# A change to a kernel

A Trainium2 kernel in Tile. Each change is traced through the code before it is run; then its result is given, and at the end why.

## The inputs

From the reference program:

~~~python
D_MODEL = 1024
BATCH = 1
SEQ = 2048
DEPTH = 2
DEC_BATCH = 1
DEC_SEQ = 512
PAST_LEN = 128
HEAD_DIM = 64
N_HEADS = D_MODEL // HEAD_DIM
N_KV_HEADS = N_HEADS // 4
GROUP = N_HEADS // N_KV_HEADS
ATTN_WIDTH = N_HEADS * HEAD_DIM
KV_WIDTH = N_KV_HEADS * HEAD_DIM
ATTN_IN_WIDTH = 2 * ATTN_WIDTH + 2 * KV_WIDTH
WINDOW = 128
BLOCK = 128
NUM_BUCKETS = 32
MAX_DISTANCE = 128
N_FGROUPS = 4
FGROUP_CH = D_MODEL // N_FGROUPS
FOURIER_WIDTH = D_MODEL
RMS_EPS = 1e-6
N_MIXERS = 2
N_ATTN_LAYERS = (DEPTH + 1) // 2
N_FOURIER_LAYERS = DEPTH // 2
kernel_name = "hybrid_window_gqa_fnet_encoder"
_drawn_inputs = setup_inputs
def setup_inputs(seed: int = 0) -> dict:
    key = jax.random.key(seed)
    ks = jax.random.split(key, 12)
    f32 = jnp.float32
    return {
        "x_prompt": jax.random.normal(ks[0], (BATCH, SEQ, D_MODEL), f32),
        "x_sample": jax.random.normal(ks[1], (DEC_BATCH, DEC_SEQ, D_MODEL), f32),
        "rel_bias": 0.5 * jax.random.normal(ks[2], (NUM_BUCKETS, N_HEADS), f32),
        "attn_norm": 1.0 + 0.02 * jax.random.normal(ks[3], (N_ATTN_LAYERS, D_MODEL), f32),
        "attn_w_in": jax.random.normal(ks[4], (N_ATTN_LAYERS, D_MODEL, ATTN_IN_WIDTH), f32) * D_MODEL ** -0.5,
        "attn_w_out": jax.random.normal(ks[5], (N_ATTN_LAYERS, ATTN_WIDTH, D_MODEL), f32) * ATTN_WIDTH ** -0.5,
        "attn_sink": 0.5 * jax.random.normal(ks[6], (N_ATTN_LAYERS, N_HEADS), f32),
        "fourier_norm": 1.0 + 0.02 * jax.random.normal(ks[7], (N_FOURIER_LAYERS, D_MODEL), f32),
        "fourier_w_gate": jax.random.normal(ks[8], (N_FOURIER_LAYERS, D_MODEL, FOURIER_WIDTH), f32) * D_MODEL ** -0.5,
        "fourier_w_out": jax.random.normal(ks[9], (N_FOURIER_LAYERS, FOURIER_WIDTH, D_MODEL), f32) * FOURIER_WIDTH ** -0.5,
        "final_norm": 1.0 + 0.02 * jax.random.normal(ks[10], (D_MODEL,), f32),
    }
def setup_inputs(seed=0):
    import zlib
    import numpy as np
    out = dict(_drawn_inputs(seed))
    spreads = {}
    factors = {'attn_norm': 8.0, 'attn_sink': 8.0, 'fourier_norm': 36.032, 'final_norm': 8.532}
    for name, (base, spread) in spreads.items():
        noise = np.random.default_rng([zlib.crc32(name.encode()), seed]).standard_normal(out[name].shape)
        drawn = base * np.exp(spread * noise) if base else spread * noise
        out[name] = __import__('jax').numpy.asarray(drawn.astype(out[name].dtype))
    for name, factor in factors.items():
        out[name] = (out[name] * factor).astype(out[name].dtype)
    return out
~~~

## The kernel

This version passes the check below.

~~~python
import math
from contextlib import ExitStack
import concourse.bass as bass
from concourse import mybir
from concourse.masks import make_identity
from concourse._compat import with_exitstack
F32 = mybir.dt.float32
F32R = mybir.dt.float32r
BF16 = mybir.dt.bfloat16
I32 = mybir.dt.int32
AF = mybir.ActivationFunctionType
ALU = mybir.AluOpType
PSUM = bass.MemoryType.PSUM
ISSUE = mybir.DependencyInfo(mybir.DependencyClass.NoSync, mybir.DependencyReason.DATA)
DRAM = bass.MemoryType.DRAM
P = 128
D = 1024
SEQ = 2048
DEC = 512
T = SEQ + DEC
KD = D // P
NH = 16
HD = 64
EPS = 1e-6
WARM = 12
LAG = 3
AVLAG = 2
BIG = 1.0e30
LINE = 512
LATE = (0, 8, 9, 10, 11, 12)
CH = 512
CHUNKS = [(2048, SEQ, T), (0, 0, SEQ), (512, 0, SEQ), (1024, 0, SEQ), (1536, 0, SEQ)]
def f32(ap):
    return ap.bitcast(F32)
@with_exitstack
def encoder(
    ctx, tc, x, xT, w_in, w_out, rel_bias, sink, g0, onehot, w_gate, w_fout, g1, gf, chan, tabs, mirror, y_prompt, y_sample
):
    nc = tc.nc
    PE, ACT, DVE, POOL, SP = nc.tensor, nc.scalar, nc.vector, nc.gpsimd, nc.sync
    cpool = ctx.enter_context(tc.tile_pool(name="cpool", bufs=1))
    main = ctx.enter_context(tc.tile_pool(name="main", bufs=1))
    wstack = ctx.enter_context(ExitStack())
    wp = wstack.enter_context(tc.tile_pool(name="wp", bufs=1, side="right"))
    dram = ctx.enter_context(tc.tile_pool(name="dram", bufs=1, space=DRAM))
    psum = ctx.enter_context(tc.tile_pool(name="psum", bufs=6, space=PSUM))
    ident = cpool.tile([P, P], F32, name="ident")
    make_identity(nc, ident)
    ones = cpool.tile([P, P], F32, name="ones")
    DVE.memset(ones, 1.0)
    mhalf = cpool.tile([P, 8], F32, name="mhalf")
    POOL.memset(mhalf, -0.5)
    g0s = cpool.tile([P, KD], F32, name="g0s")
    SP.dma_start(g0s, g0.rearrange("(k p) -> p k", p=P))
    x1d = dram.tile([T, D], F32, name="x1d")
    s2d = [dram.tile([n, D], F32, name=f"s2d{i}") for i, n in enumerate((SEQ, DEC))]
    odd = dram.tile([4, 2, P, D], F32, name="odd")
    gsd = dram.tile([4, P, D], F32, name="gsd")
    wsd = [dram.tile([P, 2, D], F32R, name=f"wsd{i}") for i in range(28)]
    def bank(name):
        return psum.tile([P, 512], F32, tag="bank", name=name)
    def inv_rms(ss, n, name):
        inv = main.tile([P, 8], F32, tag="inv", bufs=2, name=name)
        DVE.tensor_scalar(inv[:, :n], ss[:, :n], 1.0 / D, EPS, ALU.mult, ALU.add)
        POOL.tensor_tensor(inv[:, :n], inv[:, :n], mhalf[:, :n], ALU.pow)
        return inv
    def matmul3(out, a, b, start, stop, w=None):
        PE.matmul(out, a[0], b[0], start=start, stop=False)
        PE.matmul(out, a[0], b[1], start=False, stop=False)
        PE.matmul(out, a[1], b[0], start=False, stop=stop)
    def load_w(c, n, name, lo_engine=None, late=None):
        w = wp.tile([P, 2, D], F32R, align_bytes=LINE, tag="w", bufs=4, name=f"w{name}")
        if c:
            SP.dma_start(f32(w), f32(wsd[n]))
            return w[:, 0], w[:, 1]
        w32 = stage[late is not None or n > 19 or n in (6, 7, 18, 19)](f"w32{name}")
        load = SP.dma_start(w32, w_in[n] if n < 20 else w_out[(n - 20) // 4, (n - 20) % 4])
        if late:
            after(load, late)
        ACT.copy(w[:, 0], w32)
        if lo_engine is None:
            for i in range(4):
                cs = slice(i * 256, i * 256 + 256)
                POOL.tensor_tensor(w[:, 1, cs], w32[:, cs], f32(w[:, 0, cs]), ALU.subtract)
        else:
            lo_engine.tensor_tensor(w[:, 1], w32, f32(w[:, 0]), ALU.subtract)
        if late or n not in LATE:
            (SP if lo_engine else POOL).dma_start(f32(wsd[n]), f32(w))
        return w[:, 0], w[:, 1]
    stage = []
    def after(ins, anchor):
        if anchor is not None:
            tc.add_manual_dep(ins.ins, anchor.ins.name, ISSUE, reason="issue order")
    def attention_phase():
        with ExitStack() as es:
            ap = es.enter_context(tc.tile_pool(name="attn", bufs=1))
            spsum = es.enter_context(tc.tile_pool(name="spsum", bufs=1, space=PSUM))
            stage.append(lambda name: wp.tile([P, D], F32, align_bytes=LINE, tag="uT", bufs=8, name=name))
            stage.append(lambda name: ap.tile([P, D], F32, tag="x", bufs=3, name=name))
            def stats(c):
                tok, lo_t, hi_t = CHUNKS[c]
                nt = min(640, hi_t - tok) // P
                ss = main.tile([P, 8], F32, tag="ss", bufs=2, name=f"ss{c}")
                def one(i):
                    xt = ap.tile([P, D], F32, tag="x", bufs=3, name=f"xs{c}_{i}")
                    after(SP.dma_start(xt, x[tok + i * P : tok + (i + 1) * P, :]), last_exp[0])
                    sq = ACT.activation(xt, xt, AF.Square, accum_out=ss[:, i : i + 1])
                    after(sq, last_exp[0])
                return [lambda i=i: one(i) for i in range(nt)] + [lambda: inv_rms(ss, nt, f"inv{c}")]
            def spread(c, inv):
                tok, lo_t, hi_t = CHUNKS[c]
                nt = min(640, hi_t - tok) // P
                invb = ap.tile([P, 640], F32, tag="invb", name=f"invb{c}")
                for i0 in range(0, nt, 4):
                    m = min(4, nt - i0)
                    ps = bank(f"ib{c}_{i0}")
                    dg = ap.tile([P, 4, P], F32, tag="tmp", bufs=2, name=f"dg{c}_{i0}")
                    DVE.tensor_tensor(
                        dg[:, :m], ident.unsqueeze(1).to_broadcast([P, m, P]),
                        inv[:, i0 : i0 + m].unsqueeze(2).to_broadcast([P, m, P]), ALU.mult,
                    )
                    PE.matmul(ps[:, : m * P], ones, dg[:, :m].rearrange("p i q -> p (i q)"), start=True, stop=True)
                    ACT.copy(invb[:, i0 * P : (i0 + m) * P], ps[:, : m * P])
                return invb
            def make_h(c, invb):
                tok, lo_t, hi_t = CHUNKS[c]
                n = min(640, hi_t - tok)
                hs, halo = [], []
                for k in range(KD):
                    if invb is None:
                        if k % 2 == 0:
                            xk2 = wp.tile([P, 2, CH], F32, align_bytes=LINE, tag="uT", bufs=8, name=f"xk{c}_{k}")
                        xk = xk2[:, k % 2]
                    else:
                        xk = ap.tile([P, 640], F32, tag="xk", bufs=2, name=f"xk{c}_{k}")
                    SP.dma_start(xk[:, :n], xT[k * P : (k + 1) * P, tok : tok + n])
                    if invb is not None:
                        after(POOL.tensor_tensor(xk[:, :n], xk[:, :n], invb[:, :n], ALU.mult), last_evac[0])
                    h = main.tile([P, 2, CH], F32R, align_bytes=LINE, tag="hT", bufs=8, name=f"h{c}_{k}")
                    gk = g0s[:, k : k + 1]
                    ACT.activation(h[:, 0, :], xk[:, :CH], AF.Copy, scale=gk)
                    DVE.scalar_tensor_tensor(h[:, 1, :], xk[:, :CH], gk, f32(h[:, 0, :]), ALU.mult, ALU.subtract)
                    hs.append((h[:, 0], h[:, 1]))
                    if n > CH:
                        if k % 4 == 0:
                            hl = wp.tile([P, 4, 2, P], F32R, align_bytes=LINE, tag="uT", bufs=8, name=f"hl{c}_{k}")
                        ACT.activation(hl[:, k % 4, 0], xk[:, CH:], AF.Copy, scale=gk)
                        DVE.scalar_tensor_tensor(
                            hl[:, k % 4, 1], xk[:, CH:], gk, f32(hl[:, k % 4, 0]), ALU.mult, ALU.subtract
                        )
                        halo.append((hl[:, k % 4, 0], hl[:, k % 4, 1]))
                return hs, halo
            idle = ap.tile([P, 512], BF16, tag="s", bufs=2, name="idle")
            DVE.memset(idle, 0.0)
            ps = bank("idle")
            for i in range(WARM):
                PE.matmul(ps, idle[:, :P], idle, start=True, stop=True)
            early = [load_w(0, 8, "k0_0", DVE)]
            hs, halo = make_h(0, None)
            early.append(load_w(0, 9, "k0_1", DVE))
            def bias_rows():
                rowd = dram.tile([NH, 512], F32, name="rowd")
                rb = ap.tile([33, NH], F32, tag="tmp", bufs=2, name="rb")
                DVE.memset(rb[32:33], 1.0)
                SP.dma_start(rb[:32], rel_bias)
                oh = ap.tile([33, 512], F32, tag="s", bufs=2, name="oh")
                SP.dma_start(oh, onehot)
                bp = bank("bp")
                PE.matmul(bp[:NH], rb, oh, start=True, stop=True)
                brow = ap.tile([NH, 512], F32, tag="tmp", bufs=2, name="brow")
                DVE.tensor_copy(brow, bp[:NH])
                SP.dma_start(rowd, brow)
                sk = ap.tile([P, NH], F32, tag="sk", name="sk")
                SP.dma_start(sk, bass.AP(sink.tensor, sink.offset, [[0, P], [1, NH]]))
                DVE.tensor_scalar(sk, sk, -1.0, None, ALU.mult)
                return rowd, sk
            spt = []
            for i in range(2):
                s = spsum.tile([P, 512], F32, name=f"spt{i}")
                DVE.memset(s, 0.0)
                spt.append(s)
            kall = ap.tile([P, 4, 2, 768], F32R, align_bytes=LINE, name="kwin")
            kwin = [kall[:, g] for g in range(4)]
            vblk = {}
            nS = [0]
            last_exp, last_evac = [None], [None]
            def scaled(ps, invb, name):
                if invb is not None:
                    DVE.tensor_tensor(ps, ps, invb[:, :CH], ALU.mult)
                return ps
            def kv_proj(c, hs, halo, norms=None, early=None):
                tok, lo_t, hi_t = CHUNKS[c]
                first = tok == lo_t
                own0 = 0 if first else P
                n = CH - own0
                if not first:
                    for g in range(4):
                        DVE.tensor_copy(kwin[g][:, :, 0:256], f32(kwin[g][:, :, 512:768]))
                inv = invb = None
                def evac_k(t, ps, n, wc):
                    ps = scaled(ps, invb, f"k{t}")
                    for j in range(2):
                        kw = kwin[2 * t + j]
                        sp = ps[j * 64 : j * 64 + 64, :n]
                        cs = slice(wc, wc + n)
                        for rows in (slice(0, 64), slice(64, 128)):
                            ACT.copy(kw[rows, 0, cs], sp)
                            DVE.tensor_tensor(kw[rows, 1, cs], sp, f32(kw[rows, 0, cs]), ALU.subtract)
                wk = early or [load_w(c, 8 + t, f"k{c}_{t}", DVE) for t in range(2)]
                def wslice(w, k, c0, n):
                    hi, lo = w[k // 4]
                    ks = slice((k % 4) * 256 + c0, (k % 4) * 256 + c0 + n)
                    return hi[:, ks], lo[:, ks]
                def cols(h, c0, n):
                    return h[0][:, c0 : c0 + n], h[1][:, c0 : c0 + n]
                kps = [bank(f"kp{c}_{t}")[:, :n] for t in range(2)]
                for k in range(KD):
                    for t in range(2):
                        matmul3(kps[t], wslice(wk, k, t * P, P), cols(hs[k], own0, n), k == 0, k == KD - 1)
                if halo:
                    ps = bank(f"kh{c}")[:, :256]
                    for k in range(KD):
                        matmul3(ps, halo[k], wslice(wk, k, 0, 256), k == 0, k == KD - 1)
                    kh = ap.tile([P, 256], F32, tag="tmp", bufs=2, name=f"kh{c}")
                    ACT.copy(kh, ps)
                wv = []
                if norms is not None:
                    wv.append(load_w(c, 10, f"v{c}_0", DVE))
                    inv = norms()
                else:
                    for t in range(2):
                        evac_k(t, kps[t], n, own0 + P)
                wv += [load_w(c, 10 + t, f"v{c}_{t}", DVE) for t in range(len(wv), 2)]
                blocks = [(hs, own0 + i * P, (tok + own0) // P + i) for i in range(n // P)]
                if halo:
                    blocks.append((halo, 0, tok // P + 4))
                for i0 in range(0, len(blocks), 4):
                    group = blocks[i0 : i0 + 4]
                    ps = [bank(f"vp{c}_{i0}_{i}")[:, :256] for i in range(len(group))]
                    for k in range(KD):
                        for i, (src, c0, b) in enumerate(group):
                            matmul3(ps[i], cols(src[k], c0, P), wslice(wv, k, 0, 256), k == 0, k == KD - 1)
                    for i, (src, c0, b) in enumerate(group):
                        v = ap.tile([P, 4, 2, HD], F32R, align_bytes=LINE, tag="v", bufs=6, name=f"v{c}_{b}")
                        vp = ps[i].rearrange("p (g d) -> p g d", g=4)
                        sc = 0.5
                        if inv is not None:
                            sc = ap.tile([P, 1], F32, tag="vsc", bufs=2, name=f"vsc{c}_{b}")
                            DVE.tensor_scalar(sc, inv[:, i : i + 1], 0.5, None, ALU.mult)
                        ACT.activation(v[:, :, 0, :], vp, AF.Copy, scale=sc)
                        DVE.scalar_tensor_tensor(v[:, :, 1, :], vp, sc, f32(v[:, :, 0, :]), ALU.mult, ALU.subtract)
                        vblk[b] = v
                if norms is not None:
                    invb = spread(c, inv)
                    for t in range(2):
                        evac_k(t, kps[t], n, own0 + P)
                if halo:
                    pt = bank(f"kht{c}")[:, :256]
                    for t in range(2):
                        PE.transpose(pt[:, t * P : t * P + P], kh[:, t * P : t * P + P], ident)
                        evac_k(t, pt[:, t * P : t * P + P], P, CH + P)
                return invb
            def qg_proj(c, p, hs, res, invb=None):
                steps = []
                st = {}
                def load():
                    st["q"] = load_w(c, p, f"q{c}_{p}", None if p else DVE)
                    st["g"] = load_w(c, 12 + p, f"g{c}_{p}", None if p else DVE)
                def mm(which, k):
                    if k == 0:
                        st["ps" + which] = bank(f"{which}p{c}_{p}")
                    ks = slice(k * P, (k + 1) * P)
                    w = st[which]
                    matmul3(st["ps" + which], (w[0][:, ks], w[1][:, ks]), hs[k], k == 0, k == KD - 1)
                def evac_q():
                    ps = scaled(st["psq"], invb, f"q{p}")
                    qab = ap.tile([P, 2, CH], F32R, align_bytes=LINE, tag="qab", bufs=2, name=f"qab{c}_{p}")
                    qa, qb = qab[:, 0], qab[:, 1]
                    ACT.activation(qa[0:64], ps[0:64], AF.Copy, scale=-0.125)
                    DVE.scalar_tensor_tensor(qa[64:128], ps[0:64], -0.125, f32(qa[0:64]), ALU.mult, ALU.subtract)
                    ACT.activation(qb[64:128], ps[64:128], AF.Copy, scale=-0.125)
                    DVE.scalar_tensor_tensor(qb[0:64], ps[64:128], -0.125, f32(qb[64:128]), ALU.mult, ALU.subtract)
                    res["q"] = (qa, qb)
                def evac_g():
                    ps = scaled(st["psg"], invb, f"g{p}")
                    th = ap.tile([P, CH], F32, tag="tmp", bufs=2, name=f"th{c}_{p}")
                    ACT.activation(th, ps, AF.Tanh, scale=0.5)
                    s = ap.tile([P, CH], F32, tag="s", bufs=2, name=f"s{c}_{p}")
                    DVE.scalar_tensor_tensor(s, th, 1.0, ps, ALU.add, ALU.mult)
                    res["s"] = s
                steps.append(load)
                for k in range(KD):
                    steps.append(lambda k=k: mm("q", k))
                steps.append(evac_q)
                for k in range(KD):
                    steps.append(lambda k=k: mm("g", k))
                steps.append(evac_g)
                return steps
            def attention(c, p, res, uTs):
                tok, lo_t, hi_t = CHUNKS[c]
                g = p // 2
                st = {}
                def start():
                    bt = ap.tile([P, 2, 386], F32, tag="bias", bufs=2, name=f"b{c}_{p}")
                    SP.dma_start(
                        bt[:, :, 1:385],
                        bass.AP(rowd.tensor, rowd.offset + p * 1024, [[1, P], [512, 2], [1, 384]]),
                    )
                    DVE.tensor_copy(bt[:, :, 0], sk[:, 2 * p : 2 * p + 2])
                    DVE.tensor_copy(bt[:, :, 385], sk[:, 2 * p : 2 * p + 2])
                    st["bias"] = bt
                    uT = wp.tile([P, 2, CH], F32R, align_bytes=LINE, tag="uT", bufs=8, name=f"uT{c}_{p}")
                    uTs.append((uT[:, 0], uT[:, 1]))
                    st["uT"] = uT
                def span(b):
                    gb = tok // P + b
                    k0 = 1 if tok + b * P == lo_t else 0
                    k1 = 2 if tok + (b + 1) * P == hi_t else 3
                    return gb, k0, k1
                def scores(b, j):
                    gb, k0, k1 = span(b)
                    q = res["q"][j][:, b * P : (b + 1) * P]
                    ps = spt[nS[0] % 2]
                    nS[0] += 1
                    for part in range(2):
                        PE.matmul(
                            ps[:, 2 + k0 * P : 2 + k1 * P],
                            q,
                            kwin[g][:, part, b * P + k0 * P : b * P + k1 * P],
                            start=part == 0,
                            stop=part == 1,
                        )
                    e0, e1 = (1 + k0 * P, 386) if k1 == 3 else (0, 1 + k1 * P)
                    n = e1 - e0
                    s = ap.tile([P, 388], F32, tag="S", bufs=LAG + 2, name=f"S{c}_{p}_{b}_{j}")
                    mn, den = s[:, 386:387], s[:, 387:388]
                    DVE.tensor_tensor_reduce(
                        out=s[:, e0:e1], in0=ps[:, 1 + e0 : 1 + e1], in1=st["bias"][:, j, 386 - e1 : 386 - e0][:, ::-1],
                        scale=1.0, scalar=3.0e38, op0=ALU.add, op1=ALU.min, accum_out=mn,
                    )
                    last_exp[0] = ACT.activation(
                        s[:, e0:e1], s[:, e0:e1], AF.Exp, bias=mn, scale=-1.0, accum_out=den
                    )
                    DVE.reciprocal(den, den)
                    ks = slice(1 + k0 * P, 1 + k1 * P)
                    DVE.tensor_scalar(s[:, ks], s[:, ks], den, None, ALU.mult)
                    st[b, j] = s
                def transp(b, j):
                    gb, k0, k1 = span(b)
                    s = st.pop((b, j))
                    if j == 0:
                        st["pt", b] = ap.tile([P, 2, 3, 2, P], F32R, align_bytes=LINE, tag="pt", bufs=2, name=f"pts{c}_{p}_{b}")
                    hi, lo = (st["pt", b][:, i] for i in range(2))
                    ps = bank(f"pt{c}_{p}_{b}_{j}").rearrange("p (k q) -> p k q", q=P)
                    for kb in range(k0, k1):
                        PE.transpose(ps[:, kb, :], s[:, 1 + kb * P : 1 + (kb + 1) * P], ident)
                    ACT.copy(hi[:, k0:k1, j, :], ps[:, k0:k1, :])
                    DVE.tensor_tensor(lo[:, k0:k1, j, :], ps[:, k0:k1, :], f32(hi[:, k0:k1, j, :]), ALU.subtract)
                def av(b):
                    gb, k0, k1 = span(b)
                    pts = st.pop(("pt", b))
                    hi, lo = (pts[:, i] for i in range(2))
                    if b % 2 == 0:
                        st["av"] = bank(f"av{c}_{p}_{b}")
                    out = st["av"][:, (b % 2) * 256 : (b % 2) * 256 + 256]
                    for kb in range(k0, k1):
                        v = vblk[gb - 1 + kb][:, g].rearrange("p a d -> p (a d)")
                        for part, pt in enumerate((hi, lo)):
                            PE.matmul(
                                out, v, pt[:, kb].rearrange("p h q -> p (h q)"),
                                start=kb == k0 and part == 0, stop=kb == k1 - 1 and part == 1,
                            )
                def out_evac(b):
                    ps = st["av"].rearrange("p (b h q) -> p b h q", b=2, h=2)
                    t2 = ap.tile([64, 2, 2, P], F32, tag="t2", bufs=1, name=f"t2{c}_{p}_{b}")
                    last_evac[0] = ACT.copy(t2, ps[64:128])
                    o = ap.tile([P, 2, P], F32, tag="o", bufs=2, name=f"o{c}_{p}_{b}")
                    for j in range(2):
                        DVE.tensor_tensor(o[64 * j : 64 * j + 64], ps[0:64, :, j], t2[:, :, j], ALU.add)
                    cs = slice((b - 1) * P, (b + 1) * P)
                    of = o.rearrange("p b q -> p (b q)")
                    eng = DVE if p == 7 and b == 3 else POOL
                    eng.tensor_tensor(of, of, res["s"][:, cs], ALU.mult)
                    uT = st["uT"]
                    ACT.copy(uT[:, 0, cs], of)
                    eng.tensor_tensor(uT[:, 1, cs], of, f32(uT[:, 0, cs]), ALU.subtract)
                return start, scores, transp, av, out_evac
            def out_proj(c, uTs):
                tok = CHUNKS[c][0]
                steps = []
                st = {}
                def mm(half, k):
                    if k == 0:
                        st["ps"] = [bank(f"op{c}_{half}_{i}") for i in range(4)]
                    if k % 2 == 0:
                        st["w"] = load_w(c, 20 + half * 4 + k // 2, f"o{c}_{half}_{k}")
                    hi, lo = st["w"]
                    ws = slice((k % 2) * 512, (k % 2) * 512 + 512)
                    for i in range(4):
                        cs = slice(i * P, (i + 1) * P)
                        a = (uTs[k][0][:, cs], uTs[k][1][:, cs])
                        matmul3(st["ps"][i], a, (hi[:, ws], lo[:, ws]), k == 0, k == KD - 1)
                def evac(half):
                    for i in range(4):
                        rows = slice(tok + i * P, tok + (i + 1) * P)
                        cols = slice(half * 512, half * 512 + 512)
                        xt = main.tile([P, 512], F32, tag="xr", bufs=3, name=f"xr{c}_{half}_{i}")
                        SP.dma_start(xt, x[rows, cols])
                        DVE.tensor_tensor(xt, xt, st["ps"][i], ALU.add)
                        SP.dma_start(x1d[rows, cols], xt)
                for half in range(2):
                    for k in range(KD):
                        steps.append(lambda half=half, k=k: mm(half, k))
                    steps.append(lambda half=half: evac(half))
                return steps
            HB = [(b, j) for b in range(4) for j in range(2)]
            tail = []
            bias = []
            def first_norms():
                bias.extend(bias_rows())
                return [s() for s in stats(0)][-1]
            for c in range(len(CHUNKS)):
                if c:
                    hs, halo = make_h(c, invb)
                for s in tail:
                    s()
                if c:
                    invb0 = kv_proj(c, hs, halo)
                else:
                    invb0 = kv_proj(c, hs, halo, first_norms, early)
                rowd, sk = bias
                uTs = []
                res = [{} for p in range(8)]
                at = [attention(c, p, res[p], uTs) for p in range(8)]
                for s in qg_proj(c, 0, hs, res[0], invb0):
                    s()
                at[0][0]()
                fill = []
                for i in range(64 + LAG + AVLAG):
                    p, n = divmod(i, 8)
                    if n == 0 and i < 64:
                        if p < 7:
                            fill = qg_proj(c, p + 1, hs, res[p + 1], invb0)
                            fill.pop(0)()
                            at[p + 1][0]()
                            if i == 0 and c == 0:
                                for s in fill[:8]:
                                    s()
                                fill = fill[8:]
                        else:
                            op = out_proj(c, uTs)
                            fill, rest, tail = op[:4], op[4:7], op[7:]
                    if c + 1 < len(CHUNKS):
                        if i == 24:
                            norm_steps = stats(c + 1)
                        if i >= 28 and i % 4 == 0 and norm_steps:
                            inv = norm_steps.pop(0)()
                        elif i == 56:
                            invb = spread(c + 1, inv)
                    if c == 0 and i % 8 == 3 and 2 <= p < 8:
                        load_w(0, LATE[p - 2], f"late{p}", late=last_exp[0])
                    if i < 64:
                        at[p][1](*HB[n])
                    k = i - LAG
                    if 0 <= k < 64:
                        at[k // 8][2](*HB[k % 8])
                    if i < 64:
                        m = len(fill) * (n + 1) // 8 - len(fill) * n // 8
                        todo = fill[len(fill) * n // 8 :][:m]
                        for s in todo[: m // 2]:
                            s()
                    k -= AVLAG
                    if 0 <= k < 64 and k % 2 == 1:
                        b = k % 8 // 2
                        at[k // 8][3](b)
                        if b % 2 == 1:
                            at[k // 8][4](b)
                    if i < 64:
                        for s in todo[m // 2 :]:
                            s()
                    elif rest:
                        rest.pop(0)()
            return tail
    def fourier_phase(tail):
        with ExitStack() as es:
            fp = es.enter_context(tc.tile_pool(name="four", bufs=1, reuse_waits="tile"))
            psum2 = es.enter_context(tc.tile_pool(name="psum2", bufs=2, space=PSUM, reuse_waits="tile"))
            gb = fp.tile([P, D], F32, tag="gb", bufs=1, name="g1b")
            SP.dma_start(gb, bass.AP(g1.tensor, g1.offset, [[0, P], [1, D]]))
            mir = fp.tile([P, 120], I32, name="mir")[:, :8]
            SP.dma_start(mir, mirror)
            ch = fp.tile([P, 2, 2, 256], F32R, tag="tab", bufs=2, name="chan_sb")
            POOL.dma_start(ch, chan)
            def zt(name):
                return zp.tile([P, D], F32, tag="Z", bufs=14, name=name)
            def load_res(w, name, stage):
                res, steps = [], []
                def load(half, k2):
                    w32 = stage(f"w32{name}{half}_{k2}")
                    SP.dma_start(w32, w[half, k2])
                    for kk in range(2):
                        t = fp.tile([P, 2, 512], F32R, align_bytes=LINE, tag="wres", bufs=16, name=f"wr{name}{half}_{k2}_{kk}")
                        src = w32[:, kk * 512 : kk * 512 + 512]
                        ACT.copy(t[:, 0], src)
                        DVE.tensor_tensor(t[:, 1], src, f32(t[:, 0]), ALU.subtract)
                        res.append((t[:, 0], t[:, 1]))
                for half in range(2):
                    for k2 in range(4):
                        steps.append(lambda half=half, k2=k2: load(half, k2))
                return res, steps
            def split_T(src, name, flip=False):
                out = []
                for hf in range(2):
                    ps = bank(f"tr{name}_{hf}")
                    for k in range(4):
                        c0 = (hf * 4 + k) * P
                        PE.transpose(ps[:, k * P : (k + 1) * P], src[:, c0 : c0 + P], ident)
                    t = main.tile([P, 2, 512], F32R, align_bytes=LINE, tag="hT", bufs=8, name=f"tT{name}_{hf}")
                    src4 = ps.rearrange("p (k q) -> p k q", k=4)
                    if flip:
                        src4 = src4[:, :, ::-1]
                    hi, lo = (t[:, i].rearrange("p (k q) -> p k q", k=4) for i in range(2))
                    ACT.copy(hi, src4)
                    DVE.tensor_tensor(lo, src4, f32(hi), ALU.subtract)
                    for k in range(4):
                        out.append((t[:, 0, k * P : (k + 1) * P], t[:, 1, k * P : (k + 1) * P]))
                return out
            def sumsq(src, name):
                ss = main.tile([P, 8], F32, tag="ss", bufs=2, name=f"ss{name}")
                junk = fp.tile([P, D], BF16, tag="junk", bufs=1, name=f"jk{name}")
                ACT.activation(junk, src, AF.Square, accum_out=ss[:, 0:1])
                return inv_rms(ss, 1, f"inv{name}")
            def norm_T(t):
                xt = fp.tile([P, D], F32, tag="x", bufs=3, name=f"x1_{t}")
                SP.dma_start(xt, x1d[t * P : (t + 1) * P, :])
                inv = sumsq(xt, f"b{t}")
                DVE.scalar_tensor_tensor(xt, xt, inv[:, 0:1], gb, ALU.mult, ALU.mult)
                return split_T(xt, f"b{t}")
            def channel_dft(t, hT, zscale):
                z = zt(f"z{t}")
                for hf in range(2):
                    ps = bank(f"z{t}_{hf}")
                    for gg in range(2):
                        for kk in range(2):
                            matmul3(
                                ps[:, gg * 256 : gg * 256 + 256], hT[hf * 4 + gg * 2 + kk],
                                (ch[:, kk, 0], ch[:, kk, 1]), kk == 0, kk == 1,
                            )
                    ACT.activation(z[:, hf * 512 : hf * 512 + 512], ps, AF.Copy, scale=zscale)
                return z
            def gate(t, hT, halves=(0, 1)):
                for half in halves:
                    ps = psum2.tile([P, 512], F32, tag="acc", name=f"gp{t}_{half}")
                    for k in range(KD):
                        matmul3(ps, hT[k], wg[half * KD + k], k == 0, k == KD - 1)
                    th = main.tile([P, 512], F32, tag="xr", bufs=3, name=f"gt{t}_{half}")
                    ACT.activation(th, ps, AF.Tanh, scale=0.5)
                    DVE.scalar_tensor_tensor(th, th, 1.0, ps, ALU.add, ALU.mult)
                    dst, t0 = (s2d[0], t) if t < SEQ // P else (s2d[1], t - SEQ // P)
                    SP.dma_start(dst[t0 * P : (t0 + 1) * P, half * 512 : half * 512 + 512], th)
            def tt(out, a, b, op):
                DVE.tensor_tensor(out, a, b, op)
            def radix4(z, name):
                e, f = zt(f"e{name}"), zt(f"f{name}")
                tt(e, z[0], z[2], ALU.add)
                tt(z[0], z[0], z[2], ALU.subtract)
                tt(f, z[1], z[3], ALU.add)
                tt(z[1], z[1], z[3], ALU.subtract)
                w2 = zt(f"w{name}")
                tt(w2, e, f, ALU.subtract)
                tt(e, e, f, ALU.add)
                return e, w2, z[0], z[1]
            def s2_tile(name):
                return fp.tile([P, D], F32, tag="s2", bufs=3, name=name)
            def x_tile(name):
                return fp.tile([P, D], F32, tag="x", bufs=3, name=name)
            order = [[16, 17, 18, 19]] + [[a, a + 4, a + 8, a + 12] for a in range(4)]
            ahead = []
            wg, loads = load_res(w_gate, "g", s2_tile)
            for i, s in enumerate(tail):
                s()
                if i in (4, 6):
                    ahead.append(norm_T(order[0][len(ahead)]))
                if i >= 2 and loads:
                    loads.pop(0)()
            for s in loads:
                s()
            wstack.close()
            zp = es.enter_context(tc.tile_pool(name="zp", bufs=1, side="right", reuse_waits="tile"))
            todo = [t for tiles in order for t in tiles][2:]
            parts = []
            pend = []
            for gi, tiles in enumerate(order):
                zs = []
                for t in tiles:
                    hT = ahead.pop(0)
                    if todo:
                        ahead.append(norm_T(todo.pop(0)))
                    zs.append(channel_dft(t, hT, 1.0 if gi == 0 else 0.5))
                    pend.append((t, hT))
                    if len(pend) > (3 if gi == 4 else 1):
                        gate(*pend.pop(0))
                r = radix4(zs, f"r{gi}")
                if gi == 0:
                    for i in range(4):
                        SP.dma_start(gsd[i], r[i])
                else:
                    parts.append(r[:2])
                    for i in range(2):
                        SP.dma_start(odd[gi - 1, i], r[2 + i])
            gfb = fp.tile([P, D], F32, tag="gb", bufs=1, name="gfb")
            SP.dma_start(gfb, bass.AP(gf.tensor, gf.offset, [[0, P], [1, D]]))
            def rows(ap, r):
                return bass.AP(ap.tensor, ap.offset + r[0] * D, [[r[1] * D, P], [1, D]])
            def position(name, tab, gr, gs, tiles):
                s2s = []
                for r in tiles:
                    s2 = s2_tile(f"s2{name}_{r[0]}")
                    src, off = (s2d[0], 0) if r[0] < SEQ else (s2d[1], SEQ)
                    if r[2] is None:
                        SP.dma_start(s2, rows(src, (r[0] - off, r[1])))
                    else:
                        at = bass.IndirectOffsetOnAxis(ap=mir[:, r[2] : r[2] + 1], axis=0)
                        POOL.indirect_dma_start(s2, None, src, at)
                    s2s.append(s2)
                tb = fp.tile([P, 6, P], F32R, tag="tab", bufs=2, name=f"tb{name}")
                POOL.dma_start(tb.rearrange("p a c -> p (a c)"), tabs[tab])
                cs, sn, ns = [(tb[:, 2 * i], tb[:, 2 * i + 1]) for i in range(3)]
                bp = bank(f"B{name}")
                asb = main.tile([P, 4, P], F32, tag="xr", bufs=3, name=f"as{name}")
                us = [zp.tile([P, D], F32, tag="u", bufs=2, name=f"u{name}_{i}") for i in range(len(tiles))]
                for hf in range(2):
                    parts = []
                    for i, g in enumerate((gr, gs)):
                        if g is not None:
                            t = main.tile([P, 2, 512], F32R, align_bytes=LINE, tag="hT", bufs=8, name=f"g{name}_{hf}_{i}")
                            gv = g[:, hf * 512 : hf * 512 + 512]
                            ACT.copy(t[:, 0], gv)
                            DVE.tensor_tensor(t[:, 1], gv, f32(t[:, 0]), ALU.subtract)
                            parts.append(t)
                    def acc(out, tabs, c0, n):
                        for i, (w, t) in enumerate(zip(tabs, parts)):
                            v = [
                                t[:, part].rearrange("p (g c) -> p g c", g=2)[:, :, c0 : c0 + n]
                                for part in range(2)
                            ]
                            matmul3(out, w, v, i == 0, i == len(parts) - 1)
                    a = bank(f"A{name}_{hf}")[:, :260].rearrange("p (g c) -> p g c", g=2)
                    acc(a, (cs, ns), 0, 130)
                    b = bp[:, hf * 256 : hf * 256 + 256].rearrange("p (g c) -> p g c", g=2)
                    acc(b, (sn, cs), P, P)
                    sa = asb[:, 2 * hf : 2 * hf + 2]
                    ACT.copy(sa, a[:, :, 0:P])
                    for i, u in enumerate(us):
                        uv = u.rearrange("p (g c) -> p g c", g=4)[:, 2 * hf : 2 * hf + 2]
                        ops = (ALU.subtract, ALU.add) if i == 0 else (ALU.add, ALU.subtract)
                        ACT.copy(uv[:, :, 0 : P + 1], a[:, :, 0 : P + 1])
                        DVE.tensor_tensor(uv[:, :, 1:P], sa[:, :, 1:P], b[:, :, 1:P], ops[0])
                        DVE.tensor_tensor(uv[:, :, P + 1 : 256], sa[:, :, 1:P], b[:, :, 1:P], ops[1])
                for u, s2 in zip(us, s2s):
                    DVE.tensor_tensor(u, u, s2, ALU.mult)
                return list(zip(us, tiles))
            def finish(uT, r, last=False):
                r0 = r[0]
                dst, off = (y_prompt, 0) if r0 < SEQ else (y_sample, SEQ)
                out = rows(dst, (r0 - off, r[1]))
                if last:
                    ss = main.tile([P, 8], F32, tag="ss", bufs=2, name="ssl")
                    junk = fp.tile([P, D], BF16, tag="junk", bufs=1, name="jkl")
                x2 = fp.tile([P, D], F32, tag="x", bufs=3, name=f"x2_{r0}")
                SP.dma_start(x2, rows(x1d, r))
                for half in range(2):
                    ps = psum2.tile([P, 512], F32, tag="acc", name=f"fo{r0}_{half}")
                    for k in range(KD):
                        matmul3(ps, uT[k], wo[half * KD + k], k == 0, k == KD - 1)
                    xs = x2[:, half * 512 : half * 512 + 512]
                    DVE.tensor_tensor(xs, xs, ps, ALU.add)
                    if last:
                        ACT.activation(junk[:, :512], xs, AF.Square, accum_out=ss[:, half : half + 1])
                if last:
                    DVE.tensor_tensor(ss[:, 0:1], ss[:, 0:1], ss[:, 1:2], ALU.add)
                    inv = inv_rms(ss, 1, "invl")
                    for half in range(2):
                        hs = slice(half * 512, half * 512 + 512)
                        DVE.scalar_tensor_tensor(x2[:, hs], x2[:, hs], inv[:, 0:1], gfb[:, hs], ALU.mult, ALU.mult)
                        (SP, ACT)[half].dma_start(out[:, hs], x2[:, hs])
                    return
                inv = sumsq(x2, f"f{r0}")
                DVE.scalar_tensor_tensor(x2, x2, inv[:, 0:1], gfb, ALU.mult, ALU.mult)
                SP.dma_start(out, x2)
            def pair(k1, R, base):
                if k1 == 0 or 2 * k1 == R:
                    return [(base + k1, R, None)]
                return [(base + k1, R, None), (base + R - k1, R, k1 if R == 16 else 0)]
            last_gates, pend = pend, []
            def step(*positions):
                new = [t for p in positions for t in position(*p)]
                if pend:
                    finish(*pend.pop(0))
                new = [(split_T(u, f"u{r[0]}", r[2] is not None), r) for u, r in new]
                for f in pend:
                    finish(*f)
                pend[:] = new
            def sample(k1, ids):
                gl = []
                for i in ids:
                    g = zt(f"gl{i}")
                    SP.dma_start(g, gsd[i])
                    gl.append(g)
                return f"s{k1}", 4 * k1, gl[0], gl[1] if len(gl) > 1 else None, pair(k1, 4, SEQ)
            first = position(*sample(1, (2, 3)))
            for half in range(2):
                for t, hT in last_gates:
                    gate(t, hT, (half,))
            wo, loads = load_res(w_fout, "f", x_tile)
            for s in loads:
                s()
            pend += [(split_T(u, f"u{r[0]}", r[2] is not None), r) for u, r in first]
            step(sample(0, (0,)), sample(2, (1,)))
            G = {}
            w0, w2 = ([parts[a][i] for a in range(4)] for i in range(2))
            A, S = ALU.add, ALU.subtract
            def pm(a, b, name):
                n = zt(name)
                tt(n, a, b, A)
                tt(a, a, b, S)
                return n, a
            def emit(*ks):
                step(*((f"p{k1}", k1, *G[k1], pair(k1, 16, 0)) for k1 in ks))
            e, g4r = pm(w0[0], w0[2], "e0")
            f, g4s = pm(w0[1], w0[3], "f0")
            r0, r8 = pm(e, f, "r0")
            G[0], G[8], G[4] = (r0, None), (r8, None), (g4r, g4s)
            emit(0, 8)
            c2 = math.sqrt(0.5)
            sm, df = pm(w2[1], w2[3], "sm")
            g2r = zt("g2r")
            DVE.scalar_tensor_tensor(g2r, df, c2, w2[0], ALU.mult, A)
            DVE.scalar_tensor_tensor(w2[0], df, -c2, w2[0], ALU.mult, A)
            g2s = zt("g2s")
            DVE.scalar_tensor_tensor(g2s, sm, c2, w2[2], ALU.mult, A)
            DVE.scalar_tensor_tensor(w2[2], sm, c2, w2[2], ALU.mult, S)
            G[2], G[6] = (g2r, g2s), (w2[0], w2[2])
            emit(4)
            pc, qs = [], []
            for a in range(4):
                for i, l in enumerate((pc, qs)):
                    t = zt(f"od{a}_{i}")
                    SP.dma_start(t, odd[a, i])
                    l.append(t)
            tcs, tsn = [pc[0]], [qs[0]]
            for a in range(1, 4):
                ca, sa = math.cos(math.pi * a / 8), math.sin(math.pi * a / 8)
                tmp = zt(f"tm{a}")
                ACT.mul(tmp, qs[a], sa)
                c_ = zt(f"tc{a}")
                DVE.scalar_tensor_tensor(c_, pc[a], ca, tmp, ALU.mult, S)
                ACT.mul(tmp, pc[a], sa)
                DVE.scalar_tensor_tensor(qs[a], qs[a], ca, tmp, ALU.mult, A)
                tcs.append(c_)
                tsn.append(qs[a])
            emit(2)
            e0c, e1c = pm(tcs[0], tcs[2], "e0c")
            o0c, o1c = pm(tcs[1], tcs[3], "o0c")
            e0s, e1s = pm(tsn[0], tsn[2], "e0s")
            o0s, o1s = pm(tsn[1], tsn[3], "o0s")
            g1r, g7r = pm(e0c, o0c, "g1r")
            g1s, g7s = pm(o0s, e0s, "g1s")
            g3r, g5r = pm(e1c, o1s, "g3r")
            g5s, g3s = pm(o1c, e1s, "g5s")
            G[1], G[7], G[3], G[5] = (g1r, g1s), (g7r, g7s), (g3r, g3s), (g5r, g5s)
            for k1 in (6, 1, 7, 3, 5):
                emit(k1)
            for i, f in enumerate(pend):
                finish(*f, last=i == len(pend) - 1)
    fourier_phase(attention_phase())
def bucket(rel):
    import numpy as np
    half, exact = 16, 8
    n = np.abs(rel)
    big = exact + (np.log(np.maximum(n, 1) / exact) / math.log(128 / exact) * (half - exact)).astype(np.int32)
    return (rel > 0) * half + np.where(n < exact, n, np.minimum(big, half - 1))
def constants():
    import numpy as np
    r = 255 - np.arange(512)
    inside = np.abs(r) <= 128
    onehot = np.zeros((33, 512), np.float32)
    onehot[bucket(r)[inside], np.arange(512)[inside]] = -1.0
    onehot[32, ~inside] = BIG
    def parts(a):
        m, e = np.frexp(a)
        hi = np.ldexp(np.round(m * 4096.0) / 4096.0, e)
        return hi.astype(np.float32), (a - hi).astype(np.float32)
    c = np.arange(256)
    ang = 2.0 * np.pi * ((c[:, None] * np.where(c <= 128, c, c - 128)[None, :]) % 256) / 256.0
    f = np.where(c[None, :] <= 128, np.cos(ang), np.sin(ang)) * 2.0 ** -9.5
    chan = np.stack([h.reshape(2, P, 256) for h in parts(f)])
    chan = np.ascontiguousarray(chan.transpose(2, 1, 0, 3))
    n2, k2 = np.arange(P)[:, None], np.arange(P)[None, :]
    tabs = []
    for k1 in range(9):
        th = 2.0 * np.pi * ((n2 * (k1 + 16 * k2)) % SEQ) / SEQ
        cs, sn = parts(np.cos(th)), parts(np.sin(th))
        tabs.append(np.concatenate([cs[0], cs[1], sn[0], sn[1], -sn[0], -sn[1]], axis=1))
    p = np.arange(P)
    mirror = np.stack([3 + 4 * (127 - p)] + [16 - k1 + 16 * (127 - p) for k1 in range(1, 8)], axis=1)
    return onehot, chan, np.stack(tabs), mirror.astype(np.int32)
def layout(x_prompt, x_sample, rel_bias, attn_norm, attn_w_in, attn_w_out, attn_sink,
           fourier_norm, fourier_w_gate, fourier_w_out, final_norm):
    import numpy as np
    onehot, chan, tabs, mirror = constants()
    x = np.concatenate([x_prompt[0], x_sample[0]], axis=0)
    w = attn_w_in[0]
    def cols(a):
        return a.reshape(KD, P, -1, P).transpose(2, 1, 0, 3).reshape(-1, P, D)
    def wide(a):
        return a.reshape(2, 4, P, 256).transpose(0, 2, 1, 3).reshape(2, P, D)
    w_in = np.concatenate([cols(w[:, :1024]), wide(w[:, 1024:1280]), wide(w[:, 1280:1536]), cols(w[:, 1536:])], axis=0)
    def halves(a):
        return a.reshape(4, 2, P, 2, 512).transpose(3, 0, 2, 1, 4).reshape(2, 4, P, D)
    j = np.arange(256)
    perm = (np.arange(0, D, 256)[:, None] + np.where(j <= 128, j, 384 - j)[None, :]).reshape(-1)
    return {
        "x": x, "xT": x.T, "w_in": w_in, "w_out": halves(attn_w_out[0]), "rel_bias": rel_bias,
        "sink": attn_sink[0], "g0": attn_norm[0], "onehot": onehot,
        "w_gate": halves(fourier_w_gate[0][:, perm]), "w_fout": halves(fourier_w_out[0][perm]),
        "g1": fourier_norm[0], "gf": final_norm, "chan": chan, "tabs": tabs, "mirror": mirror,
    }
_OUTS = [((SEQ, D), 'float32'), ((DEC, D), 'float32')]
def kernel(**inputs):
    import numpy as _np
    import concourse.bacc as _bacc
    import concourse.tile as _tile
    from concourse import mybir as _mybir
    from concourse.bass_utils import run_bass_kernel_spmd as _run
    nc = _bacc.Bacc("TRN2", target_bir_lowering=False, num_devices=1)
    arrays, args = {}, []
    for name, a in layout(**{k: _np.asarray(v) for k, v in inputs.items()}).items():
        a = _np.ascontiguousarray(a)
        arrays[f"in_{name}_dram"] = a
        args.append(nc.dram_tensor(f"in_{name}_dram", a.shape, _mybir.dt.from_np(a.dtype), kind="ExternalInput").ap())
    for i, (shape, dtype) in enumerate(_OUTS):
        dt = _mybir.dt.from_np(_np.dtype(dtype))
        args.append(nc.dram_tensor(f"out_{i}_dram", shape, dt, kind="ExternalOutput").ap())
    with _tile.TileContext(nc) as tc:
        encoder(tc, *args)
    r = _run(nc, [arrays], core_ids=[0])
    got = [r.results[0][f"out_{i}_dram"] for i in range(len(_OUTS))]
    return got[0].reshape(1, SEQ, D), got[1].reshape(1, DEC, D)
~~~

## The check

Each version is built for the chip and then run in the instruction-level simulator with its race detector on. The run must end, and the outputs must be finite and agree with the reference within bounds. A version can fail by a data race, a semaphore race, a deadlock, NaN or inf, wrong values, a read of memory that it has not written, or a refusal by the build. The simulator fills memory that was never written with NaN and refuses most reads of bytes that still belong to an earlier tile. Tile gives a tile its slot at its first write; tiles of one tag take their slots in the order in which the code first writes them, while other ready work may be reordered; a deadlock over slots is found when the kernel is built. The race detector takes semaphore waits and drains, with what follows from them, as order. Queue order serves between TensorE's matmuls and transposes, except in the row-tile case below; on another engine it does not order a compute instruction's write after an earlier compute instruction's read, whatever the distance. It also counts as data races, when nothing orders them, two engines on one PSUM bank and 32-partition quadrant, reads included; two matmuls from different row tiles of one tiling mode into one bank and quadrant; and two Pool instructions in which different Q7 cores both read or both write the same 16 partitions, the cores being counted from each operand's start partition. A wait on an engine's compute instruction covers its earlier compute instructions. Most reads of SBUF or PSUM bytes last written under another tensor's name are refused, padding included.

## Change 1, to the kernel above

~~~diff
--- before.py
+++ after.py
@@ -96,13 +96,13 @@
             ap = es.enter_context(tc.tile_pool(name="attn", bufs=1))
             spsum = es.enter_context(tc.tile_pool(name="spsum", bufs=1, space=PSUM))
             stage.append(lambda name: wp.tile([P, D], F32, align_bytes=LINE, tag="uT", bufs=8, name=name))
-            stage.append(lambda name: ap.tile([P, D], F32, tag="x", bufs=3, name=name))
+            stage.append(lambda name: ap.tile([P, D], F32, tag="x", bufs=4, name=name))
             def stats(c):
                 tok, lo_t, hi_t = CHUNKS[c]
                 nt = min(640, hi_t - tok) // P
                 ss = main.tile([P, 8], F32, tag="ss", bufs=2, name=f"ss{c}")
                 def one(i):
-                    xt = ap.tile([P, D], F32, tag="x", bufs=3, name=f"xs{c}_{i}")
+                    xt = ap.tile([P, D], F32, tag="x", bufs=4, name=f"xs{c}_{i}")
                     after(SP.dma_start(xt, x[tok + i * P : tok + (i + 1) * P, :]), last_exp[0])
                     sq = ACT.activation(xt, xt, AF.Square, accum_out=ss[:, i : i + 1])
                     after(sq, last_exp[0])
@@ -132,7 +132,7 @@
                             xk2 = wp.tile([P, 2, CH], F32, align_bytes=LINE, tag="uT", bufs=8, name=f"xk{c}_{k}")
                         xk = xk2[:, k % 2]
                     else:
-                        xk = ap.tile([P, 640], F32, tag="xk", bufs=2, name=f"xk{c}_{k}")
+                        xk = ap.tile([P, D], F32, tag="x", bufs=4, name=f"xk{c}_{k}")[:, :640]
                     SP.dma_start(xk[:, :n], xT[k * P : (k + 1) * P, tok : tok + n])
                     if invb is not None:
                         after(POOL.tensor_tensor(xk[:, :n], xk[:, :n], invb[:, :n], ALU.mult), last_evac[0])
@@ -457,8 +457,8 @@
                             inv = norm_steps.pop(0)()
                         elif i == 56:
                             invb = spread(c + 1, inv)
-                    if c == 0 and i % 8 == 3 and 2 <= p < 8:
-                        load_w(0, LATE[p - 2], f"late{p}", late=last_exp[0])
+                    if c == 0 and i % 8 == 3 and 1 <= p < 7:
+                        load_w(0, LATE[p - 1], f"late{p}", late=last_exp[0])
                     if i < 64:
                         at[p][1](*HB[n])
                     k = i - LAG
@@ -530,9 +530,9 @@
                 junk = fp.tile([P, D], BF16, tag="junk", bufs=1, name=f"jk{name}")
                 ACT.activation(junk, src, AF.Square, accum_out=ss[:, 0:1])
                 return inv_rms(ss, 1, f"inv{name}")
-            def norm_T(t):
+            def norm_T(t, queue=SP):
                 xt = fp.tile([P, D], F32, tag="x", bufs=3, name=f"x1_{t}")
-                SP.dma_start(xt, x1d[t * P : (t + 1) * P, :])
+                queue.dma_start(xt, x1d[t * P : (t + 1) * P, :])
                 inv = sumsq(xt, f"b{t}")
                 DVE.scalar_tensor_tensor(xt, xt, inv[:, 0:1], gb, ALU.mult, ALU.mult)
                 return split_T(xt, f"b{t}")
@@ -580,7 +580,7 @@
             for i, s in enumerate(tail):
                 s()
                 if i in (4, 6):
-                    ahead.append(norm_T(order[0][len(ahead)]))
+                    ahead.append(norm_T(order[0][len(ahead)], ACT))
                 if i >= 2 and loads:
                     loads.pop(0)()
             for s in loads:
~~~

### Trace

1. The diff, hunk by hunk.
 - The staging lambda `stage[1]` and `stats.one`: tag "x" of pool `attn` goes from `bufs=3` to `bufs=4`.
 - `make_h`, for chunks with `invb`: `xk` leaves its own tag "xk" (2 bufs, [P, 640]) and becomes the first 640 columns of a [P, 1024] tile of tag "x".
 - The late loads: the condition changes from `2 <= p < 8` with `LATE[p - 2]` to `1 <= p < 7` with `LATE[p - 1]`. This touches tags "x" and "w" and the DRAM tiles `wsd`.
 - `norm_T` gains a `queue` argument. The fourier tag "x" is unchanged.
 - The two `norm_T` calls inside the tail loop issue their load from ACT.

2. Space. Tag "x" grows by 1 * 4096 bytes per partition. Tag "xk" disappears, giving back 2 * 2560 = 5120 bytes. The pool shrinks by 1024 bytes, so no space refusal arises here.

3. Late loads. `LATE` has six entries, and p = 1..6 gives indices 0..5, so n = 0, 8, 9, 10, 11, 12 are all still loaded. The first call is at i = 11 and the last at i = 51. `last_exp[0]` is set from i = 0, so `late` is truthy and `wsd[n]` is written in each case. Chunk 1 reads `wsd[n]` only later in the code, as a tracked read of the same tile. Every one of the 28 `wsd` tiles keeps its writer.

4. `norm_T` on ACT. A DMA issued from ACT is HWDGE, and the source and destination dtypes are both F32, so no cast is involved. The x1d rows of tiles 16 and 17 were written in chunk 0, and Tile tracks that dependency whichever queue issues the load. This hunk closes.

5. Operand check on the new `xk`. The DMA writes `xk[:, :n]` with n = 640 or 512. The readers use `[:, :n]`, `[:, :CH]` and, only when n > 512, `[:, CH:]`. Since `xk` is already sliced to 640 columns, `xk[:, CH:]` is 128 wide and matches `hl[:, k % 4, 0]`. No unwritten byte is read.

6. Who now shares tag "x" around the start of chunk 1? Its tiles are first written in code order. At the end of chunk 0 these include the late `w32` tiles (last at i = 51), then the `w32` tiles of `out_proj(0)`, because `n > 19` selects `stage[1]`. `out_proj` yields 18 steps: half 0 k = 0..7, evac, half 1 k = 0..7, evac. The split is `op[:4]`, `op[4:7]`, `op[7:]`. So `fill` and `rest` stage n = 20, 21, 22, 23 (k = 0, 2, 4, 6). `tail` starts at half 0 k = 7 and contains all of half 1, which stages n = 24..27.

7. The tail of chunk 0 calls `load_w(c, ...)` with the `c` captured by `out_proj(0, ...)`, which is 0. Hence `if c:` is false and n = 24..27 do take a `w32` tile of tag "x". The loop top for chunk 1 reads `hs, halo = make_h(c, invb)` and only then `for s in tail: s()`. The first-write order in tag "x" is therefore xk1_0, ..., xk1_7, then w32o0_1_0 (n = 24).

8. Does each xk1_k get released without the tail? Chunk 1 is `(0, 0, SEQ)`, so n = min(640, 2048) = 640 > 512 and the halo branch runs. At k = 0, `hl = wp.tile(... tag="uT", bufs=8 ...)` is claimed, and both `ACT.activation(hl[:, k % 4, 0], xk[:, CH:], ...)` and the DVE instruction read `xk`. So xk1_0 stays live until hl1_0 has a slot.

9. Which tiles hold the 8 slots of tag "uT" then? In chunk 0, `attention` creates uT0_0..uT0_7, first written in `out_evac`. The q/g staging for n up to 5 and 12..17 uses the same tag, but its last use is the load at i = 32 (n = 5 and 17). n = 6, 7, 18, 19 go to tag "x". Once uT0_7 is written, all eight slots belong to uT0_0..uT0_7. Each uT0_k is read in both halves: `mm(half, k)` uses `uTs[k]`. Its last reader is half 1, inside the tail. So hl1_0 can take a slot only after the half 1 k = 0 matmuls have read uT0_0.

10. What do those matmuls need? `load_w(0, 24, ...)` gives `st["w"]` through `SP.dma_start(w32, ...)`, `ACT.copy(w[:, 0], w32)` and the POOL subtraction. Its `w32` is the tag "x" tile after xk1_7.

11. Running the four slots by hand. xk1_0, xk1_1, xk1_2 and xk1_3 each take one as the older staging tiles drain. All four have halo reads into the single tile hl1_0 (`if k % 4 == 0`). None can be released before hl1_0 exists. xk1_4 waits for xk1_0's slot, xk1_5..7 queue behind it, and w32o0_1_0 is behind them.

12. Could the scheduler escape by moving ready work forward? Tail work could overtake `make_h`, but w32o0_1_0 may not make its first write before xk1_4..xk1_7 in its own tag. With four slots and eight earlier tiles, reordering cannot help. The circle is: hl1_0 waits for the uT0_0 release, which waits for the half 1 k = 0 matmuls, then the n = 24 weights, then an "x" slot behind xk1_7, then the xk1_0 release, and then hl1_0.

13. Was this circle open before? With tag "xk" apart, xk1_0 and xk1_1 could stall on hl1_0 while w32o0_1_0 took a free slot of the separate tag "x". The tail ran, freed uT0_0, and `make_h(1)` continued. The separate tag was the way out, and the merged tag removes it. The four buffers are one short of even holding xk1_4.

14. Other places. In later chunks the tail loads go through `wsd` with `if c:` and need no "x" tile, so the circle is peculiar to the boundary between chunks 0 and 1. The stats tiles xs1_0..4 come at i = 28..44, before all this, and are released by `Square`. No new race or unwritten read was found.

15. Weighing. The only fault is the slot circle between tags "x" and "uT". It is present on every schedule, since it rests on slot counts and first-write order. Such a circle is found when the kernel is built, before any value is computed. The forecast is a deadlock at the move from chunk 0 to chunk 1.

Verdict before the run: it deadlocks (chance of passing: 3 in 100).

### Result

The version deadlocked.

~~~text
DeadlockException: Deadlock detected!
Tile xk1_4_2460 (needed by I-2461, InstDMACopy from kernel.py::136) is waiting for a slot of tag 'x' of pool 'attn' (bufs=4); all of that tag's slots are held by xk1_0_2427, xk1_1_2436, xk1_2_2444, xk1_3_2452.
Tile b1_2_3165 (needed by I-3167, InstTensorCopy from kernel.py::309) is waiting for a slot of tag 'bias' of pool 'attn' (bufs=2); all of that tag's slots are held by b1_0_2996, b1_1_3005.
Tile hl1_0_2433 (needed by I-2434, InstActivation from kernel.py::147) is waiting for a slot of tag 'uT' of pool 'wp' (bufs=8); all of that tag's slots are held by uT0_0_494, uT0_1_517, uT0_2_693, uT0_3_928, uT0_4_1163, uT0_5_1402, uT0_6_1643, uT0_7_1884.
Tile xr0_1_3_2669 (needed by I-2670, InstDMACopy from kernel.py::408) is waiting for a slot of tag 'xr' of pool 'main' (bufs=3); all of that tag's slots are held by xr0_1_0_2657, xr0_1_1_2661, xr0_1_2_2665.
If the tiles on a line above must be live at the same time, raise bufs= for their tag or give some of them another tag.
  line 845, in kernel: with _tile.TileContext(nc) as tc:
~~~

## Trying a fix

Step 12's circle: xk1_4 wants an x slot, held by xk1_0 to xk1_3; these await hl1_0, whose eight uT slots uT0_0 to uT0_7 hold until the tail's half 1, staged behind xk1_7. The bias and xr lines follow from the stall. The tail must be written before make_h.

~~~diff
--- before.py
+++ after.py
@@ -421,9 +421,8 @@
                 return [s() for s in stats(0)][-1]
             for c in range(len(CHUNKS)):
-                if c:
-                    hs, halo = make_h(c, invb)
                 for s in tail:
                     s()
                 if c:
+                    hs, halo = make_h(c, invb)
                     invb0 = kv_proj(c, hs, halo)
                 else:
~~~

The tiles for n = 24..27 now precede xk1_0 in tag x, so the tail can release uT0_0 and uT0_1 for hl1_0 and hl1_4. The tail reads nothing that make_h writes; the orders within uT, w, bank and xr stay as they were, and no space is added. Later chunks stage no tail weights in x. The remaining risk is a later slot circle among the shared x tiles, hidden by this stop; none was found. Chance of passing: 90 in 100.

The patched version passed the check.

The run confirms that writing the tail before `make_h` opens the circle; the patched version was not run on a chip. The patch cures the fault for the check and keeps every hunk. It gives up `make_h`'s place ahead of the tail at each chunk boundary, though only chunk 0's tail shares tag "x" with it. "The tail must be written before make_h" is too strong: a staging tag outside this circle, with space for it, could also break it.

## Why change 1 failed

First writes of one tag follow code order, a rule the check states, and ready work cannot overtake it within the tag. So tiles whose release depends on later code must not fill every slot of their tag ahead of the tile which that code needs. Before the change, the separate "xk" tag kept the tail's staging out of the queue of the tiles that the halo instructions read.

On a chip. The build stops while the instructions are being ordered, so no program exists and nothing reaches a chip.

The trace in hindsight. The forecast was right, and by the real cause. Step 12 decided it by closing the circle; steps 7 and 8 supplied the code order and the halo read, and step 9 the holders of tag "uT". The failed build did not test the late-load and ACT-queue hunks, since it stopped first. The patched version keeps both and passed, which settles them for the check together with the rest, not each alone. The trace named no second fault, and none showed.

To carry over. When a tile moves into another tag, list that tag's first writes in code order and ask whether any later one feeds the work that must release the moved tile, here through `uT`, and whether the tiles ahead of it can hold every slot until then. Include steps deferred from the previous chunk, such as `tail`, and the chunk whose loads alone use staging.
